# A change to a kernel

A Trainium2 kernel in Tile for eight cores. Each change is traced through the code before it is run; then its result is given, and at the end why.

## The inputs

From the reference program:

~~~python
D_MODEL = 2048
BATCH = 1
SEQ = 256
DEPTH = 1
PLE_DIM = 256
D_FF = 5632
EPS = 1e-6
MLA_HEADS = 8
QK_NOPE = 128
QK_ROPE = 64
QK_HEAD = QK_NOPE + QK_ROPE
V_HEAD = 128
Q_LORA = 512
KV_LORA = 256
ROPE_BASE = 10000.0
Q_BLOCK = 128
MLA_OUT = MLA_HEADS * V_HEAD
MLA_IN = Q_LORA + KV_LORA + QK_ROPE
RWKV_HEAD = 64
RWKV_HEADS = 16
RWKV_DIM = RWKV_HEADS * RWKV_HEAD
DECAY_LORA = 64
AAA_LORA = 64
GATE_LORA = 128
GN_EPS = 64e-5
RWKV_IN = 3 * RWKV_DIM + DECAY_LORA + AAA_LORA + GATE_LORA
D_MIX = MLA_OUT + RWKV_DIM
D_IN = MLA_IN + RWKV_IN
kernel_name = "hymba_mla_rwkv7_macaron_ple"
~~~

The reference program's inputs, by name, type and shape, before any split over the cores:

~~~text
x: bfloat16 [1, 256, 2048]
p: bfloat16 [1, 1, 256, 256]
norm_ffn1: bfloat16 [1, 2048]
w1_gate: bfloat16 [1, 2048, 5632]
w1_up: bfloat16 [1, 2048, 5632]
w1_down: bfloat16 [1, 5632, 2048]
norm_mix: bfloat16 [1, 2048]
w_in: bfloat16 [1, 2048, 4160]
q_a_norm: bfloat16 [1, 512]
w_q_b: bfloat16 [1, 512, 1536]
kv_a_norm: bfloat16 [1, 256]
w_kv_b: bfloat16 [1, 256, 2048]
q_norm: bfloat16 [1, 192]
k_norm: bfloat16 [1, 192]
mu_shift: bfloat16 [1, 3328]
w0: bfloat16 [1, 1024]
w_w2: bfloat16 [1, 64, 1024]
a0: bfloat16 [1, 1024]
w_a2: bfloat16 [1, 64, 1024]
w_g2: bfloat16 [1, 128, 1024]
k_k: bfloat16 [1, 1024]
k_a: bfloat16 [1, 1024]
r_k: bfloat16 [1, 16, 64]
ln_x_w: bfloat16 [1, 1024]
ln_x_b: bfloat16 [1, 1024]
w_out: bfloat16 [1, 2048, 2048]
norm_ffn2: bfloat16 [1, 2048]
w2_gate: bfloat16 [1, 2048, 5632]
w2_up: bfloat16 [1, 2048, 5632]
w2_down: bfloat16 [1, 5632, 2048]
norm_ple: bfloat16 [1, 2048]
w_ple_gate: bfloat16 [1, 2048, 2048]
w_ple_proj: bfloat16 [1, 256, 2048]
~~~

## The kernel

This version passes the check below. Parts that the changes do not touch are left out, as marked.

~~~python
import contextlib
import math
import numpy as np
import ml_dtypes
import concourse.bass as bass
from concourse import mybir
C8 = ("core_a", "core_b", "hbm")
BF = mybir.dt.bfloat16
HF = mybir.dt.float16
F32 = mybir.dt.float32
ALU = mybir.AluOpType
ACTF = mybir.ActivationFunctionType
# ... lines 13 to 33 left out
    I = np.eye(128)
# ... lines 35 to 64 left out
class Lazy:
    __slots__ = ("base", "chain", "idx")
    def __init__(self, base, chain=(), idx=None):
        self.base, self.chain, self.idx = base, chain, idx
# ... lines 69 to 72 left out
    def rearrange(self, *a, **k):
        return self._view("rearrange", *a, **k)
    def unsqueeze(self, *a, **k):
        return self._view("unsqueeze", *a, **k)
    def broadcast_to(self, *a, **k):
        return self._view("broadcast_to", *a, **k)
# ... lines 79 to 97 left out
    def box(self):
# ... lines 99 to 101 left out
        for n, d in enumerate(sh):
            if n >= len(i):
                r.append((0, d))
            elif isinstance(i[n], slice):
                a, b, _ = i[n].indices(d)
# ... lines 107 to 114 left out
        self.keep = False
# ... lines 116 to 129 left out
class Task:
    def __init__(self, alts):
# ... lines 132 to 135 left out
        self.at = 0
        self.end = self.eng = None
# ... lines 138 to 146 stand in the diff
    def add_any(self, alts, reads=(), writes=(), deps=(), lat=0, at=0):
        k = Task(alts)
        k.boost = self.boost
        k.lat, k.at = lat, at
        k.n = len(self.tasks)
        for d in deps:
            self.edge(d, k)
        for wr, group in ((False, reads), (True, writes)):
            for v in group:
                if not isinstance(v, Lazy):
                    continue
                b, box = v.base, v.box()
# ... lines 159 to 184 left out
    def run(self, goal):
        self.on = False
        tasks = self.tasks
        for k in reversed(tasks):
            k.prio = k.boost + k.alts[0][1] + max([s.prio + self.lag(k, k.alts[0][0], s.alts[0][0], w) for s, w in k.succ.items()], default=0)
        best = None
        rng = np.random.default_rng(1)
        for trial in range(TRIALS):
            spread = (0, 0.03, 0.08, 0.15)[trial % 4] if trial > 2 else 0
            noise = 1 + spread * rng.uniform(-1, 1, len(tasks))
            got = self.simulate(noise, spare=(2, 1, 0)[trial % 3], near=(120, 250)[trial // 3 % 2], goal=goal)
            if got is not None and (best is None or got[0] < best[0]):
                best = got
        for k, alt, fill in best[1]:
            if fill:
                self.pe_fill(fill)
            if alt[2] is not None:
                k.inst = alt[2]()
    def simulate(self, noise, spare, near, goal):
        tasks = self.tasks
# ... lines 205 to 210 left out
        slots = {}
        live = set()
        for b in users:
            if b.key is not None:
                slots.setdefault(b.key, [0.0] * b.cap)
        for b in users:
# ... lines 217 to 223 stand in the diff
                if b.key == "bank" and b not in live and b not in firsts:
                    firsts[b] = k
        free = {}
        mode = (True, True)
        npred = {k: len(k.pred) for k in tasks}
        ready = {k: {} for k in tasks}
        avail = [k for k in tasks if not k.pred]
        order = []
        room = spare
        while len(order) < len(tasks):
# ... lines 234 to 262 left out
            s0, _, a0 = min(cand, key=lambda c: (c[0], -c[1].rank))
# ... lines 264 to 293 left out
class Engine:
    POS = {"matmul", "transpose", "activation", "memset"}
    COST = {"V": (65, 1.05), "S": (70, 0.95), "G": (90, 2.5), "T": (8, 0.5), "P": (50, 0)}
    def __init__(self, sch, tag, eng, acttab):
        self.sch, self.tag, self.eng, self.acttab = sch, tag, eng, acttab
    def task(self, name, a, k):
# ... lines 300 to 310 left out
        c0, c1 = self.COST[self.tag]
        n = max(x.width() for x in lz) if self.tag != "T" else out.width()
        if self.tag == "T":
            src = k.get("lhsT", a[1] if len(a) > 1 else None)
            mode = (True, True)
            if isinstance(src, Lazy):
                if src.base.dtype == F32:
                    c1 = 2.0
# ... lines 319 to 322 left out
        half = all(x.base.dtype in (HF, BF) and x.base.key != "bank" for x in lz)
# ... lines 324 to 342 left out
def kernel(tc, ins, outs):
    nc = tc.nc
    out = outs[0]
    fillbox = []
    sch = Schedule(lambda n: fillbox[0](n))
    acttab = Lazy(Base((1, 1), F32, None))
    V, S, T, G, Q = [Engine(sch, g, e, acttab) for g, e in zip("VSTGP", (nc.vector, nc.scalar, nc.tensor, nc.gpsimd, nc.sync))]
# ... lines 350 to 353 left out
    with tc.sbuf_pool(name="sb", bufs=1) as sb, tc.psum_pool(name="ps", bufs=8) as ps, contextlib.ExitStack() as stk:
# ... lines 355 to 360 left out
        def bank(name):
            return lazy(lambda: ps, [128, 512], F32, name, "bank", 8, tag="bank")
# ... lines 363 to 369 left out
        def t(shape, dt, name, **kw):
            pers = name in PERS or kw.get("tag") in ("s4", "res", "rg", "sqr", "pay", "ssl", "ss8") or name.startswith("rs_")
            tag, bufs = kw.get("tag", name), kw.get("bufs", 1)
            late = not pers and lateb and name in LATE
            pool = sb if pers else cur[0]
            return lazy((lambda: lateb[1]) if late else (lambda: pool), shape, dt, name, (id(pool), tag), bufs, lateb[0] if late else None, **kw)
# ... lines 376 to 384 left out
        winpool = wstk.enter_context(tc.tile_pool(name="winp", bufs=1, side="right"))
        phase("ffn1")
        cb = t([128, cb_np.shape[1]], BF, "cb")
        def C(n, p0=0, p1=128):
            o, w = off[n]
            return cb[p0:p1, o:o + w]
# ... lines 391 to 400 left out
        S.dma_start(out=cb[:, 0:128], in_=cb_dram[:, 0:128])
        S.dma_start(out=rows[:], in_=r128(ins["norm_ffn1"][:, :]))
# ... lines 403 to 443 left out
        wts = {}
        GK = {1: [[2 * i, 2 * i + 1] for i in range(8)], 2: [[4 * i, 4 * i + 2] for i in range(4)] + [[4 * i + 1, 4 * i + 3] for i in range(4)]}
        chain = []
        def chained(inst, depth=4):
            if len(chain) >= depth:
                after(inst, chain[-depth])
            chain.append(inst)
            return inst
        def load_gu(n, i, fine=False):
            wg = ins["w%d_gate" % n][0].rearrange("(k p) f -> p k f", p=128)
            wu = ins["w%d_up" % n][0].rearrange("(k p) f -> p k f", p=128)
            w = t([128, 2, 2, 704], BF, "wgu", tag="wgu", bufs=7)
            k0, k1 = GK[n][i]
            for a, src in enumerate((wg, wu)):
                if fine:
                    for u, k in enumerate((k0, k1)):
                        chained(Q.dma_start(out=w[:, u, a, :], in_=src[:, k, :]))
                else:
                    Q.dma_start(out=w[:, :, a, :], in_=src[:, k0:k1 + 1:k1 - k0, :])
# ... lines 463 to 475 stand in the diff
        for i in range(8):
            if i % 2 == 0:
# ... lines 478 to 482 left out
        Q.dma_start(out=cb[:, 128:], in_=cb_dram[:, 128:])
        xo = t([128, 2, 256], BF, "xo")
        Q.dma_start(out=xo[:], in_=xr[:, :, bass.ds(pid * 256, 256)])
        wqb = t([128, 4, 192], BF, "wqb")
        Q.dma_start(out=wqb[:], in_=ins["w_q_b"][0].rearrange("(k p) f -> p k f", p=128))
        wkvb = t([128, 2, 256], BF, "wkvb")
        Q.dma_start(out=wkvb[:], in_=ins["w_kv_b"][0].rearrange("(k p) f -> p k f", p=128))
        wlo = t([128, 128], BF, "wlo")
        Q.dma_start(out=wlo[0:64, :], in_=ins["w_w2"][0])
        Q.dma_start(out=wlo[64:128, :], in_=ins["w_a2"][0])
        wg2 = t([128, 128], BF, "wg2")
        Q.dma_start(out=wg2[:], in_=ins["w_g2"][0])
        rope = t([128, 2, 64], F32, "rope")
        Q.dma_start(out=rope[:], in_=rope_dram[:, :].rearrange("p (t f) -> p t f", t=2))
        qng = t([128, 192], BF, "qng")
        kng = t([128, 192], BF, "kng")
        Q.dma_start(out=qng[:], in_=ins["q_norm"][0:1, :].broadcast_to([128, 192]))
        Q.dma_start(out=kng[:], in_=ins["k_norm"][0:1, :].broadcast_to([128, 192]))
        pt_in = t([128, 2, 256], BF, "pt_in")
        wpp = t([128, 2, 256], BF, "wpp")
        Q.dma_start(out=pt_in[:], in_=ins["p"][0, 0].rearrange("(t p) d -> p t d", p=128))
        Q.dma_start(out=wpp[:], in_=ins["w_ple_proj"][0].rearrange("(k p) f -> p k f", p=128))
        win = lazy(lambda: winpool, [128, 16, 576], BF, "win")
# ... lines 506 to 514 left out
        wout = t([128, 16, 256], BF, "wout", tag="w8")
        wple = None
# ... lines 517 to 542 left out
        V.tensor_copy(out=identf[:], in_=ident)
        cols = t([128, 48], F32, "cols")
        def col(i):
            return cols[:, i:i + 1]
# ... lines 547 to 551 left out
        for _ in range(16):
# ... lines 553 to 555 left out
        V.tensor_copy(out=cols[:, 0:16], in_=pcol[:, 0:16])
        xg = t([128, 16, 256], HF, "xg", tag="big8", bufs=2)
        ssx8 = t([128, 2, 4], F32, "ssx8")
        def prep_x(q):
            pbs = [bankbf("pxt", BF) for _ in range(2)]
            for kk in range(4):
                for tt in range(2):
                    c0 = (kk // 2) * 256 + tt * 128
# ... lines 564 to 578 left out
        def x_stats():
            ssx = t([128, 2], F32, "ssx")
            V.reduce_sum(out=ssx[:], in_=ssx8[:], axis=AX.X)
            V.tensor_scalar(out=ssx[:], in0=ssx[:], scalar1=1.0 / 2048, scalar2=EPS, op0=ALU.mult, op1=ALU.add)
            return rsqrt_small(ssx[:], 2, "x0")
        streams = [0]
# ... lines 585 to 591 stand in the diff
                        cc.wait_inc(m, n, acquire=[o])
            if sch.on:
                return sch.add("G", 300, go, [x for _, x in pairs], [d for d, _ in pairs], lat=dur - 300)
            go()
        def dumpl(name, ap):
            if sch.on:
                sch.add("X", 0, lambda: dump(name, real(ap)), [ap])
# ... lines 599 to 607 stand in the diff
        def either(calls):
            if not sch.on:
                e, name, a, k = calls[0]
                return getattr(e, name)(*a, **k)
            ts = [e.task(name, a, k) for e, name, a, k in calls]
            sch.add_any([x[0] for x in ts], ts[0][1], ts[0][2])
        def vg(name, **k):
            either([(V, name, (), k), (G, name, (), k)])
        def evac(out, in_, order="VS"):
            c = {"V": (V, "tensor_copy", (), dict(out=out, in_=in_)), "S": (S, "activation", (out, in_, ACTF.Copy), {})}
            either([c[x] for x in order])
        def scaled(out, in_, col_, order="SV"):
            kw = dict(out=out, in0=in_, scalar1=col_, scalar2=None, op0=ALU.mult)
            c = {"V": (V, "tensor_scalar", (), kw), "S": (S, "activation", (out, in_, ACTF.Copy), dict(scale=col_)), "G": (G, "tensor_scalar", (), kw)}
            either([c[x] for x in order])
        class Units:
# ... lines 624 to 626 left out
            def step(self, rc, want_prod):
# ... lines 628 to 648 left out
        def late_params(rB):
            pcol = bankbf("pcol", BF)
            T.transpose(pcol[:, 0:26], rows2[:, :], C("ident", 0, 26)[:, 0:26])
            V.tensor_copy(out=cols[:, 16:42], in_=pcol[:, 0:26])
            pxo = bankbf("pxo", BF)
            for j in range(2):
                for tt in range(2):
                    T.transpose(pxo[:, j * 256 + tt * 128: j * 256 + tt * 128 + 128], xo[:, tt, j * 128:(j + 1) * 128], ident)
            res = t([128, 2, 256], F32, "res0", tag="res", bufs=3)
# ... lines 658 to 663 stand in the diff
                self.n, self.xin = n, xin
                self.acc = None
            def start(self):
                self.acc = [bank("acc%d" % j) for j in range(6)]
            def mm(self, j, i):
# ... lines 669 to 679 stand in the diff
                if i >= 12:
                    return
# ... lines 682 to 686 left out
            def tail(self, rBx):
                acc = self.acc
                S.preload_act_table_set("silu_and_others")
                self.h = h = t([128, 6, 256], HF, "h", bufs=1)
                for j in self.KO:
                    for i in range(12, 16):
                        self.mm(j, i)
                    pp = 128 if j < 5 else 64
                    gs = t([128, 256], F32, "gs", bufs=2)
                    V.tensor_tensor(out=gs[0:pp, :], in0=acc[j][0:pp, 0:256], in1=rBx[0:pp, :], op=ALU.mult)
                    sg = t([128, 256], F32, "sg", bufs=2)
# ... lines 698 to 741 stand in the diff
                self.ssl = t([128, 2], F32, "ssl_" + name, tag="ssl")
                self.ss8 = t([128, 8, 2], F32, "ss8_" + name, tag="ss8", bufs=2)
# ... lines 744 to 799 stand in the diff
            if i in (1, 5, 8):
                prep_x({1: 1, 5: 2, 8: 3}[i])
# ... lines 802 to 804 left out
        fin = un.step(rc0, True)
        F1.tail(rB)
        rBp = fin()
        dumpl("c1", un.c[:])
        wqs = t([128, 4, 192], HF, "wqs")
        wks = t([128, 2, 256], HF, "wks")
# ... lines 811 to 819 left out
        def setup_mix():
            res = late_params(rB)
            for k in range(4):
                S.activation(wqs[:, k, :], wqb[:, k, :], ACTF.Copy, scale=col(22 + k))
            for k in range(2):
                S.activation(wks[:, k, :], wkvb[:, k, :], ACTF.Copy, scale=col(26 + k))
            G.tensor_scalar(out=omu[:, 0:5], in0=cols[:, 28:33], scalar1=-1.0, scalar2=1.0, op0=ALU.mult, op1=ALU.add)
            G.tensor_scalar(out=hw[:], in0=cols[:, 33:35], scalar1=0.5, scalar2=None, op0=ALU.mult)
            G.tensor_scalar(out=kac[:, 0:1], in0=col(36), scalar1=0.5, scalar2=None, op0=ALU.mult)
            G.tensor_scalar(out=kac[:, 1:2], in0=col(36), scalar1=-0.5, scalar2=1.0, op0=ALU.mult, op1=ALU.add)
            G.tensor_scalar(out=gqk[:], in0=col(40), scalar1=col(41), scalar2=1.0 / math.sqrt(192.0), op0=ALU.mult, op1=ALU.mult)
            G.tensor_scalar(out=blkr[:], in0=C("blk"), scalar1=col(37), scalar2=None, op0=ALU.mult)
            G.memset(epsc[:], GN_EPS * VSC * VSC)
            G.memset(ones256[:], 1.0)
            G.memset(cs[:, :, 0:1], 0.0)
            return res
# ... lines 836 to 853 stand in the diff
                    for o in range(5):
                        self.mm(o, i)
                elif i < 12:
                    for ii in range(8, 16):
                        self.last = self.mm(i - 8, ii)
# ... lines 859 to 869 stand in the diff
            wbox.append(WIn(X_))
# ... lines 871 to 881 stand in the diff
        psh, pkk, prr, pvv, pkpe = W.banks
        sch.add("P", 100, lambda: loads_mix(W.last.inst), (), [wout[:]], deps=[W.last], lat=6000)
# ... lines 884 to 888 left out
        lateb.extend([sch.add("X", 0, close_win, (), [win[:]]), None])
        sch.boost = 30000
# ... lines 891 to 897 left out
        for tt in range(2):
# ... lines 899 to 901 left out
        V.tensor_scalar(out=pj[:], in0=ppj[:].rearrange("p (t f) -> p t f", t=2), scalar1=0.5, scalar2=None, op0=ALU.mult)
        sch.boost = 0
# ... lines 904 to 912 left out
        zc = t([128, 2, 257], F32, "zc")
        G.memset(zc[:, :, 0:1], 0.0)
        zs = t([128, 3, 256], F32, "zs")
        zl = t([128, 2, 256], F32, "zl")
        def shift(dst, buf, i, c):
            zm = t([128, 256], F32, "zm", bufs=3)
            scaled(zm[:], buf[:, 0:256], col(28 + c), "SG")
# ... lines 920 to 929 stand in the diff
        dumpl("c2", un.c[:])
        shift(k_, zp[:, 1], 1, 1)
        kk2 = small("kk2", dt=BF)
        S.activation(kk2[:], k_, ACTF.Square, scale=col(35))
        pkn = bank("pkn")
        for c in range(2):
            T.matmul(pkn[:, 2 * c:2 * c + 2], lhsT=kk2[:, c * 128:(c + 1) * 128], rhs=C("blk")[:, 0:128:64], start=True, stop=True)
        rn4 = t([128, 4], F32, "rn4")
        V.tensor_scalar(out=rn4[:], in0=pkn[:, 0:4], scalar1=1e-24, scalar2=None, op0=ALU.max)
        rn = rsqrt_small(rn4[:], 4, "kk")
        rnb = small("rnb")
        evac(rnb[:].rearrange("p (a n) -> p a n", a=4), rn[:].unsqueeze(2).broadcast_to([128, 4, 64]), "SV")
# ... lines 942 to 949 stand in the diff
        sch.add("P", 100, lambda: loads_ffn2(lot.inst), deps=[lot])
        shift(zl[:, 1, :], zc[:, 1], 1, 4)
        gl = small("gl")
        S.activation(gl[:], zl[:, 1, :], ACTF.Tanh, scale=0.5)
        plw = bank("plw")
        T.matmul(plw[:, 0:256], lhsT=wlo[0:64, :], rhs=lo[0:64, :], start=True, stop=True)
        pla = bank("pla")
        T.matmul(pla[:, 0:256], lhsT=wlo[64:128, :], rhs=lo[64:128, :], start=True, stop=True)
        thw = small("thw")
        S.activation(thw[:], plw[:, 0:256], ACTF.Tanh, bias=hw[:, 0:1], scale=0.5)
        tha = small("tha")
        S.activation(tha[:], pla[:, 0:256], ACTF.Tanh, bias=hw[:, 1:2], scale=0.5)
# ... lines 962 to 970 stand in the diff
        mid = cs[:, :, 64]
        V.tensor_scalar(out=bp[:, 0:2], in0=mid, scalar1=H, scalar2=None, op0=ALU.mult)
        V.tensor_scalar(out=bp[:, 2:4], in0=mid, scalar1=-H, scalar2=None, op0=ALU.mult)
        km = small("km")
        vg("tensor_scalar", out=km[:], in0=tha[:], scalar1=kac[:, 0:1], scalar2=kac[:, 1:2], op0=ALU.mult, op1=ALU.add)
        kp = small("kp")
        vg("tensor_tensor", out=kp[:], in0=km[:], in1=k_, op=ALU.mult)
        V.tensor_tensor(out=zp[:, 2, 1:257], in0=pvv[:, 0:256], in1=rB1[:], op=ALU.mult)
        sc1 = t([128, 2], F32, "sc1")
        V.tensor_tensor(out=sc1[:, 0:1], in0=cs[:, 0, 128:129], in1=cs[:, 0, 64:65], op=ALU.subtract)
        V.tensor_copy(out=sc1[:, 1:2], in_=cs[:, 1, 64:65])
# ... lines 982 to 985 left out
        V.scalar_tensor_tensor(out=kkn[:], in0=k_, scalar=col(35), in1=prn[:, 0:256], op0=ALU.mult, op1=ALU.mult)
        b1 = small("b1")
        V.scalar_tensor_tensor(out=b1[:], in0=tha[:], scalar=1.0, in1=kkn[:], op0=ALU.add, op1=ALU.mult)
# ... lines 989 to 999 left out
        for c in range(2):
            tk = slice(c * 128, (c + 1) * 128)
# ... lines 1002 to 1010 left out
        for c in range(2):
            tk = slice(c * 128, (c + 1) * 128)
            XX[c] = t([128, 2, 128], HF, "XX%d" % c, bufs=2)
            XT[c] = t([128, 2, 128], HF, "XT%d" % c, bufs=2)
            for h in range(2):
                V.tensor_tensor(out=mA[:, 2 * c + h, :], in0=pA[c, h][:, 0:128], in1=C("mk4")[:, 0:128], op=ALU.mult)
                V.tensor_tensor(out=XX[c][:, h, :], in0=pA[c, h][:, 128:256], in1=C("lv1"), op=ALU.mult)
            vg("tensor_tensor", out=XT[c][:], in0=mA[:, 2 * c:2 * c + 2, :], in1=bc4(C("lv1T"), 2), op=ALU.mult)
# ... lines 1019 to 1026 stand in the diff
            hp = slice(64 * h, 64 * h + 64)
            pm = bank("pm")
# ... lines 1029 to 1031 left out
        def rk_mask(c, h, pm):
            V.tensor_tensor(out=mats[:, 2 * c + h, :], in0=pm[:, 0:384], in1=C("mk4")[:, 128:512], op=ALU.mult)
        def side_mla():
# ... lines 1035 to 1037 left out
            erx = t([128, 2], F32, "erx")
            V.tensor_scalar(out=erx[:], in0=X1.rcx[:], scalar1=EPS, scalar2=None, op0=ALU.mult)
# ... lines 1040 to 1048 stand in the diff
            for tt in range(2):
                S.activation(jk[:, 0:192], pq[:, tt * 192:(tt + 1) * 192], ACTF.Square, scale=r192, accum_out=ssq[:, tt:tt + 1])
            yield
            for tt in range(2):
                S.activation(jk[:, 192:320], pkv[:, tt * 256:tt * 256 + 128], ACTF.Square, scale=r192, accum_out=ssq[:, 2 + tt:3 + tt])
                S.activation(jk[:, 320:384], kpe[:, tt, :], ACTF.Square, scale=r192, accum_out=ssq[:, 4 + tt:5 + tt])
# ... lines 1055 to 1112 left out
            for qt in range(2):
                kw = 128 * (qt + 1)
# ... lines 1115 to 1118 left out
            for qt in range(2):
                kw = 128 * (qt + 1)
# ... lines 1121 to 1127 left out
            for qt in range(2):
                kw = 128 * (qt + 1)
# ... lines 1130 to 1135 left out
            for qt in range(2):
                kw = 128 * (qt + 1)
# ... lines 1138 to 1143 left out
            evac(PT[:], pP[:, 0:384].rearrange("p (a b) -> p a b", a=3), "SV")
            yield
            pom = bank("pom")
            T.matmul(pom[:, 0:128], lhsT=vtok[:, 0, :], rhs=PT[:, 0, :], start=True, stop=True)
            T.matmul(pom[:, 128:256], lhsT=vtok[:, 0, :], rhs=PT[:, 1, :], start=True, stop=False)
            T.matmul(pom[:, 128:256], lhsT=vtok[:, 1, :], rhs=PT[:, 2, :], start=False, stop=True)
# ... lines 1150 to 1156 stand in the diff
            for c in range(2):
                tk = slice(c * 128, (c + 1) * 128)
                vg("tensor_tensor", out=ar[:, c, 1, :], in0=r_[:, tk], in1=ep[:, c, 1:129], op=ALU.mult)
                vg("tensor_tensor", out=bk[:, c, 1, :], in0=kp[:, tk], in1=en[:, c, :], op=ALU.mult)
            zv = small("zv")
            scaled(v_, zp[:, 2, 0:256], col(30), "SG")
# ... lines 1163 to 1172 left out
            x1s = box["x1s"] = t([128, 2, 256], F32, "res_r2", tag="res", bufs=3)
# ... lines 1174 to 1204 left out
            t2 = box["t2"] = small("t2")
# ... lines 1206 to 1235 left out
        x1s = box["x1s"]
# ... lines 1237 to 1241 left out
        orw = small("orw", dt=HF)
        def outputs(c, po):
            tk = slice(c * 128, (c + 1) * 128)
# ... lines 1245 to 1262 left out
            V.tensor_tensor(out=orw[:, tk], in0=rsd[:], in1=box["t2"][:, tk], op=ALU.add)
        for c in range(2):
# ... lines 1265 to 1276 left out
            pu = bank("pu")
# ... lines 1278 to 1288 left out
            po = [bank("po0")] * 2 if c == 0 else [bank("po0"), bank("po1")]
            for h in range(2):
                hc = 2 * c + h
                hp = slice(64 * h, 64 * h + 64)
                o_ = po[h][hp, 0:128]
                T.matmul(o_, lhsT=Vtm(c, h), rhs=mats[:, hc, 256:384], start=True, stop=False)
                if c == 1:
# ... lines 1296 to 1320 stand in the diff
        sch.run(sch.tasks[-1])
        F2 = FFN(2, X2.xin)
        for i in range(12):
            if i == 7:
                wple = loads_ple()
            F2.step(i)
        X2.rstd()
        x2, rB2, rc2 = X2.newres, X2.rB, X2.rc
# ... lines 1329 to 1331 left out
        rBp = fin()
        x2s = rescale(x2, rB2, "r3")
# ... lines 1334 to 1337 left out
        V.reciprocal(out=ci[:], in_=un.c[:])
        pg = []
        def mk_ple(X_):
            def f(i):
                if not pg:
                    pg.extend([bank("pg0"), bank("pg1")])
                if i < 8:
                    for tt in range(2):
                        one(i, tt)
                elif i < 10:
                    for ii in range(8, 16):
# ... lines 1349 to 1357 stand in the diff
                for j in range(2):
# ... lines 1359 to 1378 stand in the diff
~~~

## The check

Each version is built for the chip and then run in the instruction-level simulator with its race detector on. The run must end, and the outputs must be finite and agree with the reference within bounds. A version can fail by a data race, a semaphore race, a deadlock, NaN or inf, wrong values, a read of memory that it has not written, or a refusal by the build. The simulator fills memory that was never written with NaN and refuses most reads of bytes that still belong to an earlier tile. Tile gives a tile its slot at its first write; tiles of one tag take their slots in the order in which the code first writes them, while other ready work may be reordered; a deadlock over slots is found when the kernel is built. The race detector takes semaphore waits and drains, with what follows from them, as order. Queue order serves between TensorE's matmuls and transposes, except in the row-tile case below; on another engine it does not order a compute instruction's write after an earlier compute instruction's read, whatever the distance. It also counts as data races, when nothing orders them, two engines on one PSUM bank and 32-partition quadrant, reads included; two matmuls from different row tiles of one tiling mode into one bank and quadrant; and two Pool instructions in which different Q7 cores both read or both write the same 16 partitions, the cores being counted from each operand's start partition. A wait on an engine's compute instruction covers its earlier compute instructions. Most reads of SBUF or PSUM bytes last written under another tensor's name are refused, padding included.

## Change 1, to the kernel above

~~~diff
--- before.py
+++ after.py
@@ -138,9 +138,10 @@
 class Schedule:
     def __init__(self, pe_fill):
         self.on = False
-        self.boost = 0
+        self.boost = self.turn = 0
         self.pe_fill = pe_fill
     def begin(self):
+        self.turn += 1
         self.on, self.tasks, self.hist, self.bankw = True, [], {}, {}
     def add(self, eng, dur, fn, reads=(), writes=(), deps=(), lat=0, at=0):
         return self.add_any([(eng, dur, fn)], reads, writes, deps, lat, at)
@@ -217,7 +218,7 @@
             if b.key is not None and b.tile is not None:
                 slots[b.key].pop()
                 live.add(b)
-        slots["bank"].pop()
+        slots.setdefault("bank", [0.0] * 8).pop()
         firsts = {}
         for k in tasks:
             for b in k.bases:
@@ -463,13 +464,18 @@
             wts.setdefault((n, "gu"), []).append(w)
         def load_wd(n, i, fine=False):
             wdd = ins["w%d_down" % n][0]
-            kk = 128 if i < 5 else 64
             w = t([128, 2048], BF, "wd", tag="wd", bufs=6)
-            if fine:
+            if i == 5:
+                wv, sv = [x.rearrange("p (a b c) -> p a b c", a=2, b=2) for x in (w[:], wdd)]
                 for u in range(2):
-                    chained(Q.dma_start(out=w[0:kk, u * 1024:(u + 1) * 1024], in_=wdd[i * 128:i * 128 + kk, u * 1024:(u + 1) * 1024]))
+                    d = Q.dma_start(out=wv[u * 64:u * 64 + 64, :, u], in_=sv[640:704, :, u])
+                    if fine:
+                        chained(d)
+            elif fine:
+                for u in range(2):
+                    chained(Q.dma_start(out=w[:, u * 1024:(u + 1) * 1024], in_=wdd[i * 128:i * 128 + 128, u * 1024:(u + 1) * 1024]))
             else:
-                Q.dma_start(out=w[0:kk, :], in_=wdd[i * 128:i * 128 + kk, :])
+                Q.dma_start(out=w[:], in_=wdd[i * 128:i * 128 + 128, :])
             wts.setdefault((n, "d"), []).append(w)
         region = contextlib.ExitStack()
         region.enter_context(tc.manual_schedule())
@@ -585,7 +591,7 @@
         def coll(pairs, dur, **pattern):
             def go():
                 outs_, ins_ = real([d for d, _ in pairs]), real([x for _, x in pairs])
-                streams.append(streams[-1] ^ 1)
+                streams.append((streams[-1] + 1) % 4)
                 with tc.collective(replica_groups=RG, shared_outs=outs_, sems=len(pairs), stream=streams[-1]) as cc:
                     incs = [cc.remote_dma_broadcast_einops(o, i, remote_sem=m, **pattern) for o, i, m in zip(outs_, ins_, cc.sems)]
                     for o, n, m in zip(outs_, incs, cc.sems):
@@ -599,9 +605,9 @@
             else:
                 dump(name, real(ap))
         def pe_fill(n):
-            if len(fillbox) == 1:
+            if len(fillbox) < 1 + sch.turn:
                 fillbox.append(bank("pwarm"))
-            pz = fillbox[1]
+            pz = fillbox[sch.turn]
             for _ in range(n):
                 T.matmul(pz[:, 0:128], lhsT=wz[:, 0:128], rhs=wz[:, 0:128], start=True, stop=True)
         fillbox.append(pe_fill)
@@ -658,6 +664,8 @@
             V.scalar_tensor_tensor(out=res[:], in0=pxo[:, 0:512].rearrange("p (j t) -> p j t", j=2), scalar=US,
                                    in1=rB[:].unsqueeze(1).broadcast_to([128, 2, 256]), op0=ALU.mult, op1=ALU.mult)
             return res
+        def t2(ap):
+            return ap.rearrange("p (c t) -> p c t", c=2)
         class FFN:
             KO = [5, 0, 1, 2, 3, 4]
             def __init__(self, n, xin):
@@ -669,11 +677,11 @@
                 acc, xin = self.acc, self.xin
                 k, w = GK[self.n][i // 2][i % 2], wts[(self.n, "gu")][i // 2][:, i % 2]
                 if j < 5:
-                    T.matmul(acc[j][:, 0:256], lhsT=w[:, 0, j * 128:(j + 1) * 128], rhs=xin(k), start=i == 0, stop=i == 15, skip_group_check=True)
-                    T.matmul(acc[j][:, 256:512], lhsT=w[:, 1, j * 128:(j + 1) * 128], rhs=xin(k), start=False, stop=i == 15, skip_group_check=True)
+                    T.matmul(t2(acc[j][:, 0:256]), lhsT=w[:, 0, j * 128:(j + 1) * 128], rhs=xin(k), start=i == 0, stop=i == 15, skip_group_check=True)
+                    T.matmul(t2(acc[j][:, 256:512]), lhsT=w[:, 1, j * 128:(j + 1) * 128], rhs=xin(k), start=False, stop=i == 15, skip_group_check=True)
                 else:
-                    T.matmul(acc[5][0:64, 0:256], lhsT=w[:, 0, 640:704], rhs=xin(k), start=i == 0, stop=i == 15)
-                    T.matmul(acc[5][64:128, 0:256], lhsT=w[:, 1, 640:704], rhs=xin(k), start=i == 0, stop=i == 15)
+                    T.matmul(t2(acc[5][0:64, 0:256]), lhsT=w[:, 0, 640:704], rhs=xin(k), start=i == 0, stop=i == 15)
+                    T.matmul(t2(acc[5][64:128, 0:256]), lhsT=w[:, 1, 640:704], rhs=xin(k), start=i == 0, stop=i == 15)
             def step(self, i):
                 if self.acc is None:
                     self.start()
@@ -698,44 +706,64 @@
                     S.activation(sg[0:pp, :], gs[0:pp, :], ACTF.Silu)
                     u = acc[j][:, 256:512] if j < 5 else acc[5][64:128, 0:256]
                     V.tensor_tensor(out=h[0:pp, j, :], in0=u, in1=sg[0:pp, :], op=ALU.mult)
+                    if j == 5:
+                        V.tensor_tensor(out=h[64:128, 5, :], in0=u, in1=sg[0:64, :], op=ALU.mult)
             def alloc(self):
-                self.part = [t([128, 8, 256], HF, "part%d" % j, tag="s4", bufs=7) for j in range(2)]
-                self.recv = [t([128, 8, 256], HF, "recv%d" % j, tag="s4", bufs=7) for j in range(2)]
-            def down(self, jj, ss, rBp):
-                wd, h, KO = wts[(self.n, "d")], self.h, self.KO
-                pds = [bank("pd") for s in ss]
-                def one(pd, s, k):
-                    pp = 128 if k < 5 else 64
+                self.part = [t([128, 8, 256], HF, "part0", tag="s4", bufs=7), t([128, 2, 8, 128], HF, "part1", tag="s4", bufs=7)]
+                self.recv = [t([128, 8, 256], HF, "recv0", tag="s4", bufs=7), t([128, 2, 8, 128], HF, "recv1", tag="s4", bufs=7)]
+            def prod(self, o, s, j, k, th, start, stop):
+                m = 2 * s + j
+                p = slice(0, 128) if k < 5 else (slice(0, 64) if m // 4 % 2 == 0 else slice(64, 128))
+                T.matmul(o, lhsT=wts[(self.n, "d")][k][p, m * 128:(m + 1) * 128], rhs=self.h[p, k, th], start=start, stop=stop, skip_group_check=True)
+            def down0(self, rBp):
+                pds = [bank("pd") for _ in range(4)]
+                al = slice(0, 256)
+                def one(b, u, k):
+                    self.prod(pds[b][:, u * 256:(u + 1) * 256], 2 * b + u, 0, k, al, k == 5 and u == 0, k == 4)
+                for b in (0, 2):
                     for u in range(2):
-                        m = 2 * (s + u) + jj
-                        T.matmul(pd[:, u * 256:(u + 1) * 256], lhsT=wd[k][0:pp, m * 128:(m + 1) * 128], rhs=h[0:pp, k, :],
-                                 start=k == KO[0] and u == 0, stop=k == KO[5], skip_group_check=True)
-                for pd, s in zip(pds, ss):
-                    one(pd, s, KO[0])
-                if len(ss) == 4:
-                    for pd, s in zip(pds[:2], ss[:2]):
-                        for k in KO[1:5]:
-                            one(pd, s, k)
-                for pd, s in zip(pds, ss):
-                    if not (len(ss) == 4 and s < 4):
-                        for k in KO[1:5]:
-                            one(pd, s, k)
-                    one(pd, s, KO[5])
-                    V.tensor_tensor(out=self.part[jj][:, s:s + 2, :], in0=pd[:].rearrange("p (u t) -> p u t", u=2),
+                        for i in range(2):
+                            one(b + i, u, 5)
+                for b in range(2):
+                    for k in range(4):
+                        for u in range(2):
+                            one(b, u, k)
+                for b in range(4):
+                    if b > 1:
+                        for k in range(4):
+                            for u in range(2):
+                                one(b, u, k)
+                    for u in range(2):
+                        one(b, u, 4)
+                    V.tensor_tensor(out=self.part[0][:, 2 * b:2 * b + 2, :], in0=pds[b][:].rearrange("p (u t) -> p u t", u=2),
                                     in1=rBp[:].unsqueeze(1).broadcast_to([128, 2, 256]), op=ALU.mult)
-            def send(self, jj):
-                r, p = self.recv[jj], self.part[jj]
-                coll([(r[:], p[:])], 3000, rearrange="R p S f -> S p R f")
-            def sum8(self, j):
+                coll([(self.recv[0][:], self.part[0][:])], 2600, rearrange="R p S f -> S p R f")
+            def down1(self, c, rBp):
+                pds = [bank("pd") for _ in range(2)]
+                tk = slice(c * 128, (c + 1) * 128)
+                def one(b, q, k, start=False):
+                    self.prod(pds[b][:, q * 128:(q + 1) * 128], 4 * b + q, 1, k, tk, start, k == 4)
+                for q in range(4):
+                    one(0, q, 5, q == 0)
+                    one(1, (q + 2) % 4, 5, q == 0)
+                for b in range(2):
+                    for k in range(5):
+                        for q in range(4):
+                            one(b, q, k)
+                    V.tensor_tensor(out=self.part[1][:, c, 4 * b:4 * b + 4, :], in0=pds[b][:].rearrange("p (q t) -> p q t", q=4),
+                                    in1=rBp[:, tk].unsqueeze(1).broadcast_to([128, 4, 128]), op=ALU.mult)
+                coll([(self.recv[1][:, c], self.part[1][:, c])], 2400, rearrange="R p S f -> S p R f")
+            def sum8(self, c=None):
                 pu = bank("psum8")
+                n = 256 if c is None else 128
                 for r in range(8):
-                    T.matmul(pu[:, 0:256], lhsT=C("half"), rhs=self.recv[j][:, r, :], start=r == 0, stop=r == 7)
-                return pu[:, 0:256]
+                    T.matmul(pu[:, 0:n], lhsT=C("half"), rhs=self.recv[0][:, r, :] if c is None else self.recv[1][:, c, r, :], start=r == 0, stop=r == 7)
+                return pu[:, 0:n]
         class Exchange:
             def __init__(self, resid, gcol, name):
                 self.resid, self.gcol, self.name = resid, gcol, name
                 self.newres = t([128, 2, 256], F32, "res_" + name, tag="res", bufs=3)
-                self.allg = [t([128, 8, 256], HF, "allg%d" % j, tag="s4", bufs=7) for j in range(2)]
+                self.allg = [t([128, 2, 8, 128], HF, "allg%d" % j, tag="s4", bufs=7) for j in range(2)]
                 self.rg = t([128, 2, 256], F32, "rg_" + name, tag="rg")
                 self.sqs = t([128, 2, 256], BF, "sq_" + name, tag="sqr")
                 self.pay = t([128, 2, 256], HF, "pay_" + name, tag="pay", bufs=2)
@@ -744,56 +772,54 @@
                 for j in range(2):
                     S.activation(self.rg[:, j, :], resid[:, j, :], ACTF.Copy, scale=gcol(j))
             def xin(self, k):
-                return self.allg[k % 2][:, k // 2, :]
-            def piece(self, j, pu):
-                V.scalar_tensor_tensor(out=self.pay[:, j, :], in0=pu, scalar=self.gcol(j), in1=self.rg[:, j, :], op0=ALU.mult, op1=ALU.add)
-                V.tensor_tensor(out=self.newres[:, j, :], in0=pu, in1=self.resid[:, j, :], op=ALU.add)
-                S.activation(self.sqs[:, j, :], self.newres[:, j, :], ACTF.Square)
-                if j == 0:
-                    a = self.allg[0]
-                    coll([(a[:], self.pay[:, 0, :])], 2400, repeat="R p f -> S p R f")
-            def finish(self):
-                pss = bank("pss")
-                for tt in range(2):
-                    for jj in range(2):
-                        T.matmul(pss[:, tt:tt + 1], lhsT=self.sqs[:, jj, tt * 128:(tt + 1) * 128], rhs=C("ones")[:, 0:1], start=jj == 0, stop=jj == 1)
-                V.tensor_copy(out=self.ssl[:], in_=pss[:, 0:2])
-                a, ss8 = self.allg[1], self.ss8
-                coll([(a[:], self.pay[:, 1, :]), (ss8[:], self.ssl[:])], 2400, repeat="R p f -> S p R f")
+                return self.allg[k % 2][:, :, k // 2, :]
+            def piece(self, j, c0, c1, pu):
+                tk = slice(c0 * 128, c1 * 128)
+                V.scalar_tensor_tensor(out=self.pay[:, j, tk], in0=pu, scalar=self.gcol(j), in1=self.rg[:, j, tk], op0=ALU.mult, op1=ALU.add)
+                V.tensor_tensor(out=self.newres[:, j, tk], in0=pu, in1=self.resid[:, j, tk], op=ALU.add)
+                S.activation(self.sqs[:, j, tk], self.newres[:, j, tk], ACTF.Square)
+            def send(self, parts, stats=False):
+                pairs = [(self.allg[j][:, c], self.pay[:, j, c * 128:(c + 1) * 128]) for j, c in parts]
+                if stats:
+                    pss = bank("pss")
+                    for tt in range(2):
+                        for jj in range(2):
+                            T.matmul(pss[:, tt:tt + 1], lhsT=self.sqs[:, jj, tt * 128:(tt + 1) * 128], rhs=C("ones")[:, 0:1], start=jj == 0, stop=jj == 1)
+                    V.tensor_copy(out=self.ssl[:], in_=pss[:, 0:2])
+                    pairs.append((self.ss8[:], self.ssl[:]))
+                coll(pairs, 2100, repeat="R p f -> S p R f")
             def rstd(self):
                 rcx = self.rcx = t([128, 2], F32, "rcx")
                 V.reduce_sum(out=rcx[:], in_=self.ss8[:].rearrange("p r t -> p t r"), axis=AX.X)
                 V.scalar_tensor_tensor(out=rcx[:], in0=rcx[:], scalar=1.0 / 2048, in1=un.epc[:], op0=ALU.mult, op1=ALU.add)
                 self.rc = rsqrt_small(rcx[:], 2, self.name)
                 self.rB = bcast_cols(self.rc, self.name)
-        def ffn_exchange(F, resid, gcol, name, rBp, step, rstd_after=11, hook=None, pre=None, record=None):
+        def ffn_exchange(F, resid, gcol, name, rBp, step, hook=None, pre=None, record=None):
             F.alloc()
-            F.down(0, [0, 2, 4, 6], rBp)
-            F.send(0)
+            F.down0(rBp)
             if resid is None:
                 resid = pre()
             X_ = Exchange(resid, gcol, name)
-            F.down(1, [0, 2], rBp)
-            X_.piece(0, F.sum8(0))
-            F.down(1, [4, 6], rBp)
-            F.send(1)
-            if record:
-                sch.begin()
-                record(X_, F)
+            F.down1(0, rBp)
+            X_.piece(0, 0, 2, F.sum8())
+            X_.send([(0, 0), (0, 1)])
+            F.down1(1, rBp)
+            sch.begin()
+            record(X_, F)
             nx = step(X_)
-            for i in range(0, 5):
+            X_.piece(1, 0, 1, F.sum8(0))
+            X_.send([(1, 0)])
+            for i in range(8):
                 nx(i)
-            X_.piece(1, F.sum8(1))
-            nx(5)
-            X_.finish()
+            X_.piece(1, 1, 2, F.sum8(1))
+            X_.send([(1, 1)], True)
             if hook:
                 hook(X_)
-            for i in range(6, 12):
+            X_.rstd()
+            for i in range(8, 12):
                 nx(i)
-                if i == rstd_after:
-                    X_.rstd()
             return X_
-        F1 = FFN(1, lambda k: xg[:, k, :])
+        F1 = FFN(1, lambda k: t2(xg[:, k, :]))
         prep_x(0)
         for i in range(12):
             F1.step(i)
@@ -836,18 +862,23 @@
         korder2 = list(range(0, 16, 2)) + list(range(1, 16, 2))
         class WIn:
             def __init__(self, X_):
-                self.x = X_.xin
+                self.x = X_
                 self.banks = None
             def mm(self, o, i):
                 if self.banks is None:
                     self.banks = [bank("win%d" % j) for j in range(5)]
                 k = korder2[i]
                 b = self.banks[o]
+                a = self.x.allg[k % 2]
                 if o < 4:
                     c0 = (0, 320, 192, 448)[o]
-                    return T.matmul(b[:, 0:256], lhsT=win[:, k, c0:c0 + 128], rhs=self.x(k), start=i == 0, stop=i == 15)
+                    if i < 8:
+                        return T.matmul(t2(b[:, 0:256]), lhsT=win[:, k, c0:c0 + 128], rhs=self.x.xin(k), start=i == 0, stop=False, skip_group_check=True)
+                    for c in range(2):
+                        m = T.matmul(b[:, c * 128:(c + 1) * 128], lhsT=win[:, k, c0:c0 + 128], rhs=a[:, c, k // 2, :], start=False, stop=i == 15, skip_group_check=True)
+                    return m
                 for tt in range(2):
-                    T.matmul(b[:, tt * 64:(tt + 1) * 64], lhsT=self.x(k)[:, tt * 128:(tt + 1) * 128], rhs=win[:, k, 128:192],
+                    T.matmul(b[:, tt * 64:(tt + 1) * 64], lhsT=a[:, tt, k // 2, :], rhs=win[:, k, 128:192],
                              start=i == 0 and tt == 0, stop=i == 15, skip_group_check=True)
             def __call__(self, i):
                 if i < 8:
@@ -859,11 +890,12 @@
                     if i == 8:
                         send_z(self.banks[0])
         tiny = t([128, 2], F32, "tiny")
-        zall = t([128, 8, 256], HF, "zall", tag="s4", bufs=7)
+        zall = t([128, 2, 8, 128], HF, "zall", tag="s4", bufs=7)
         def send_z(psh):
             zsh = t([128, 256], HF, "zsh")
-            S.activation(zsh[:], psh[:, 0:256], ACTF.Copy)
-            coll([(zall[:], zsh[:])], 2400, repeat="R p f -> S p R f")
+            for c in range(2):
+                evac(zsh[:, c * 128:(c + 1) * 128], psh[:, c * 128:(c + 1) * 128], "SV")
+                coll([(zall[:, c], zsh[:, c * 128:(c + 1) * 128])], 2000, repeat="R p f -> S p R f")
             S.preload_act_table_set("exp_and_others")
         wbox = []
         def mk_win(X_):
@@ -871,11 +903,12 @@
             return wbox[0]
         def rec_start(X_, F):
             sch.add("X", 0, None, (), [X_.allg[0][:]])
-            sch.add("X", 0, None, (), [F.recv[1][:]], at=4600)
+            sch.add("X", 0, None, (), [F.recv[1][:, 0]], at=400)
+            sch.add("X", 0, None, (), [F.recv[1][:, 1]], at=3200)
             for k in range(16):
                 sch.add("X", 0, None, (), [win[:, k]], at=0 if k % 2 == 0 else (3000 if k < 8 else 7500))
         phase("mix")
-        X1 = ffn_exchange(F1, None, lambda j: col(16 + j), "x1", rBp, mk_win, rstd_after=8, pre=lambda: setup_mix(), record=rec_start)
+        X1 = ffn_exchange(F1, None, lambda j: col(16 + j), "x1", rBp, mk_win, pre=lambda: setup_mix(), record=rec_start)
         x1, rB1, rc1 = X1.newres, X1.rB, X1.rc
         W = wbox[0]
         dumpl("x1", x1[:])
@@ -920,10 +953,10 @@
             V.scalar_tensor_tensor(out=dst, in0=buf[:, 1:257], scalar=omu[:, c:c + 1], in1=zm[:], op0=ALU.mult, op1=ALU.add)
         r_, k_, v_ = zs[:, 0, :], zs[:, 1, :], zs[:, 2, :]
         G.tensor_scalar(out=qngs[:, 128:192], in0=qng[:, 128:192], scalar1=1.0 / math.sqrt(192.0), scalar2=None, op0=ALU.mult)
-        zsq = t([128, 6, 256], BF, "zsq")
-        for a, b in ((0, 4), (4, 6)):
-            kw = dict(out=zsq[:, a:b], in0=zall[:, a:b], in1=zall[:, a:b], op=ALU.mult)
-            either([(V, "tensor_tensor", (), kw), (G, "tensor_tensor", (), kw), (S, "activation", (zsq[:, a:b], zall[:, a:b], ACTF.Square), {})])
+        zsq = t([128, 2, 6, 128], BF, "zsq")
+        for c in range(2):
+            kw = dict(out=zsq[:, c], in0=zall[:, c, 0:6], in1=zall[:, c, 0:6], op=ALU.mult)
+            either([(V, "tensor_tensor", (), kw), (G, "tensor_tensor", (), kw), (S, "activation", (zsq[:, c], zall[:, c, 0:6], ACTF.Square), {})])
         V.tensor_tensor(out=zp[:, 1, 1:257], in0=pkk[:, 0:256], in1=rB1[:], op=ALU.mult)
         V.tensor_tensor(out=zp[:, 0, 1:257], in0=prr[:, 0:256], in1=rB1[:], op=ALU.mult)
         c2row = un.step(rc1, False)()
@@ -942,8 +975,8 @@
         prn = bank("prn")
         for c in range(2):
             T.matmul(prn[:, c * 128:(c + 1) * 128], lhsT=rnb[:, c * 128:(c + 1) * 128], rhs=identf[:], start=True, stop=True)
-        vg("tensor_tensor", out=zc[:, 0, 1:257], in0=zall[:, 6, :], in1=rB1[:], op=ALU.mult)
-        vg("tensor_tensor", out=zc[:, 1, 1:257], in0=zall[:, 7, :], in1=rB1[:], op=ALU.mult)
+        vg("tensor_tensor", out=t2(zc[:, 0, 1:257]), in0=zall[:, :, 6, :], in1=t2(rB1[:]), op=ALU.mult)
+        vg("tensor_tensor", out=t2(zc[:, 1, 1:257]), in0=zall[:, :, 7, :], in1=t2(rB1[:]), op=ALU.mult)
         lo = t([128, 256], HF, "lo")
         shift(lo[:], zc[:, 0], 0, 3)
         lot = S.activation(lo[0:64, :], lo[0:64, :], ACTF.Tanh)
@@ -962,9 +995,9 @@
         pq, pkv = bank("pq"), bank("pkv")
         for tt in range(2):
             for k in range(4):
-                T.matmul(pq[:, tt * 192:(tt + 1) * 192], lhsT=zall[:, k, tt * 128:(tt + 1) * 128], rhs=wqs[:, k, :], start=k == 0, stop=k == 3)
+                T.matmul(pq[:, tt * 192:(tt + 1) * 192], lhsT=zall[:, tt, k, :], rhs=wqs[:, k, :], start=k == 0, stop=k == 3)
             for k in range(2):
-                T.matmul(pkv[:, tt * 256:(tt + 1) * 256], lhsT=zall[:, 4 + k, tt * 128:(tt + 1) * 128], rhs=wks[:, k, :], start=k == 0, stop=k == 1)
+                T.matmul(pkv[:, tt * 256:(tt + 1) * 256], lhsT=zall[:, tt, 4 + k, :], rhs=wks[:, k, :], start=k == 0, stop=k == 1)
         for c in range(2):
             V.tensor_tensor_scan(out=cs[:, c, 1:129], data0=ones256[:], data1=thw[:, c * 128:(c + 1) * 128], initial=0.0, op0=ALU.add, op1=ALU.add)
         bp = t([128, 4], F32, "bp")
@@ -1019,8 +1052,10 @@
             for x in (XX[c], XT[c]):
                 vg("tensor_tensor", out=x[:], in0=x[:], in1=bc4(identh, 2), op=ALU.add)
         oall = [t([128, 8, 256], HF, "oall0", tag="s4", bufs=7), t([128, 2, 8, 128], HF, "oall1", tag="s4", bufs=7)]
-        def send_o(om, orw):
-            coll([(oall[0][:], om[:])] + [(oall[1][:, c], orw[:, c * 128:(c + 1) * 128]) for c in range(2)], 2400, repeat="R p f -> S p R f")
+        def send_o(om):
+            coll([(oall[0][:], om[:])], 2600, repeat="R p f -> S p R f")
+        def send_r(c, orw):
+            coll([(oall[1][:, c], orw[:, c * 128:(c + 1) * 128])], 2100, repeat="R p f -> S p R f")
         gt = small("gt")
         box = {}
         def rk_rest(c, h):
@@ -1040,9 +1075,9 @@
             pst4 = bank("pst4")
             for tt in range(2):
                 for k in range(4):
-                    T.matmul(pst4[:, tt:tt + 1], lhsT=zsq[:, k, tt * 128:(tt + 1) * 128], rhs=C("mean")[:, 0:1], start=k == 0, stop=k == 3)
+                    T.matmul(pst4[:, tt:tt + 1], lhsT=zsq[:, tt, k, :], rhs=C("mean")[:, 0:1], start=k == 0, stop=k == 3)
                 for k in range(2):
-                    T.matmul(pst4[:, 2 + tt:3 + tt], lhsT=zsq[:, 4 + k, tt * 128:(tt + 1) * 128], rhs=C("mean")[:, 1:2], start=k == 0, stop=k == 1)
+                    T.matmul(pst4[:, 2 + tt:3 + tt], lhsT=zsq[:, tt, 4 + k, :], rhs=C("mean")[:, 1:2], start=k == 0, stop=k == 1)
             ssq = t([128, 6], F32, "ssq")
             jk = t([128, 384], BF, "jk")
             r192 = 1.0 / math.sqrt(192.0)
@@ -1150,7 +1185,7 @@
             yield
             om = small("om", dt=HF)
             V.tensor_tensor(out=om[:], in0=pom[:, 0:256], in1=c2row[:], op=ALU.mult)
-            box["om"] = om
+            send_o(om)
             dumpl("om", om[:])
         def side_rwkv():
             shift(r_, zp[:, 0], 0, 0)
@@ -1296,25 +1331,21 @@
                     T.matmul(o_, lhsT=st[hp, :], rhs=ars[hp, 1, :], start=False, stop=False)
                 T.matmul(o_, lhsT=U[:, hc, :], rhs=mats[:, hc, 0:128], start=False, stop=True)
             outputs(c, po)
+            send_r(c, orw)
         S.preload_act_table_set("silu_and_others")
         dumpl("orw", orw[:])
         pwo = [bank("pwo0"), bank("pwo1")]
-        def wo_mm(i, j):
-            for c in range(2):
+        for j in range(2):
+            for k in range(8):
+                T.matmul(pwo[j][:, 0:256], lhsT=wout[:, k, j * 128:(j + 1) * 128], rhs=oall[0][:, k, :], start=k == 0, stop=False, skip_group_check=True)
+        X2 = Exchange(x1s, lambda j: col(18 + j), "x2")
+        for c in range(2):
+            tk = slice(c * 128, (c + 1) * 128)
+            for j in range(2):
                 for k in range(8):
-                    if i == 0 and c == 0:
-                        T.matmul(pwo[j][:, 0:256], lhsT=wout[:, k, j * 128:(j + 1) * 128], rhs=oall[0][:, k, :], start=k == 0, stop=False, skip_group_check=True)
-                    elif i == 1:
-                        T.matmul(pwo[j][:, c * 128:(c + 1) * 128], lhsT=wout[:, 8 + k, j * 128:(j + 1) * 128], rhs=oall[1][:, c, k, :], start=False, stop=k == 7, skip_group_check=True)
-        X2 = Exchange(x1s, lambda j: col(18 + j), "x2")
-        send_o(box["om"], orw)
-        wo_mm(0, 0)
-        wo_mm(0, 1)
-        wo_mm(1, 0)
-        X2.piece(0, pwo[0][:, 0:256])
-        wo_mm(1, 1)
-        X2.piece(1, pwo[1][:, 0:256])
-        X2.finish()
+                    T.matmul(pwo[j][:, tk], lhsT=wout[:, 8 + k, j * 128:(j + 1) * 128], rhs=oall[1][:, c, k, :], start=False, stop=k == 7, skip_group_check=True)
+                X2.piece(j, c, c + 1, pwo[j][:, tk])
+            X2.send([(0, c), (1, c)], c == 1)
         for v in (X2.allg[0], X2.allg[1], X2.ss8, X2.newres, un.c, un.epc, pj):
             v.base.keep = True
         sch.add("X", 0, None, [X2.allg[1][:]])
@@ -1349,9 +1380,9 @@
                         one(ii, i - 8)
             def one(i, tt):
                 k = korder2[i]
-                T.matmul(pg[tt][:, 0:256], lhsT=X_.xin(k)[:, tt * 128:(tt + 1) * 128], rhs=wple[:, k, :], start=i == 0, stop=i == 15)
+                T.matmul(pg[tt][:, 0:256], lhsT=X_.allg[k % 2][:, tt, k // 2, :], rhs=wple[:, k, :], start=i == 0, stop=i == 15)
             return f
-        x3t = t([128, 2, 256], F32, "x3t", tag="t2k", bufs=3)
+        x3t = t([128, 2, 256], F32, "x3t", bufs=1)
         def x3_rows(X_):
             px3 = bank("px3")
             for tt in range(2):
@@ -1359,20 +1390,29 @@
                     T.transpose(px3[:, tt * 256 + j * 128:tt * 256 + j * 128 + 128], X_.newres[:, j, tt * 128:(tt + 1) * 128], identf[:])
             for tt in range(2):
                 V.scalar_tensor_tensor(out=x3t[:, tt, :], in0=px3[:, tt * 256:(tt + 1) * 256], scalar=ci[:, tt:tt + 1], in1=pj[:, tt, :], op0=ALU.mult, op1=ALU.add)
-        X3 = ffn_exchange(F2, x2s, lambda j: col(20 + j), "x3", rBp, mk_ple, rstd_after=7, hook=x3_rows)
+        def rec3(X_, F):
+            sch.add("X", 0, None, (), [X_.allg[0][:]])
+            sch.add("X", 0, None, (), [F.recv[1][:, 0]], at=400)
+            sch.add("X", 0, None, (), [F.recv[1][:, 1]], at=3200)
+        X3 = ffn_exchange(F2, x2s, lambda j: col(20 + j), "x3", rBp, mk_ple, hook=x3_rows, record=rec3)
         x3, rc3 = X3.newres, X3.rc
         dumpl("x3", x3[:])
         oout = t([128, 2, 256], BF, "oout")
         hrc = t([128, 2], F32, "hrc")
         V.tensor_scalar(out=hrc[:], in0=rc3[:], scalar1=0.5, scalar2=None, op0=ALU.mult)
-        gth = t([128, 2, 256], F32, "gth", tag="t2k", bufs=3)
+        gth = t([128, 2, 256], F32, "gth", bufs=1)
         for tt in range(2):
             S.activation(gth[:, tt, :], pg[tt][:, 0:256], ACTF.Tanh, scale=hrc[:, tt:tt + 1])
             V.tensor_tensor(out=gth[:, tt, :], in0=gth[:, tt, :], in1=pj[:, tt, :], op=ALU.mult)
             V.tensor_tensor(out=oout[:, tt, :], in0=gth[:, tt, :], in1=x3t[:, tt, :], op=ALU.add)
         oal = [t([128, 8, 256], BF, "oall%d" % i, tag="s4", bufs=7) for i in range(2)]
         outr = out[0].rearrange("(t p) (r f) -> p t r f", p=128, r=8)
-        coll([(oal[tt][:], oout[:, tt, :]) for tt in range(2)], 0, repeat="R p f -> S p R f")
+        for tt in range(2):
+            coll([(oal[tt][:], oout[:, tt, :])], 2100, repeat="R p f -> S p R f")
+        for v in oal:
+            v.base.keep = True
+        sch.add("X", 0, None, [oal[0][:], oal[1][:]])
+        sch.run(sch.tasks[-1])
         for tt in range(2):
             Q.dma_start(out=outr[:, tt], in_=oal[tt][:])
         region.close()
~~~

### Trace

1. Hunks in order.
- `Schedule`: adds `turn`, raised by `begin`; `slots.setdefault("bank", [0.0] * 8)`.
- `load_wd`: chunk 5 of `wd` is now folded over both partition halves by two DMAs.
- `coll`: stream index modulo 4. `pe_fill`: one `pwarm` bank per turn.
- `t2` view; `acc` outputs become two-run views. `tail`: an extra write of `h[64:128, 5]`.
- `alloc`, `prod`, `down0`, `down1`, `sum8`: new down projection, 4 `pd` banks then 2 per token half; `part1` and `recv1` are `[128, 2, 8, 128]`.
- `Exchange`: `allg` is `[128, 2, 8, 128]`; `piece` and `send` work per token half. `ffn_exchange` records on every call.
- `WIn`, `zall`, `zsq`, `pq`, `pkv`, `pst4`, `zc`: re-indexed to `[c][k]`.
- `send_o` and `send_r` split; `pwo` accumulates per half; the `pg` reads are re-indexed; `x3t` and `gth` get tags of their own; the output `coll` is split and run by the scheduler.

2. `turn` and `fillbox`. Could `fillbox[sch.turn]` pick the wrong entry? `fillbox` starts with `pe_fill` at index 0. The first `begin` gives turn 1: length 1 < 2, so `pwarm` is appended at index 1. The second gives turn 2: length 2 < 3, appended at index 2, provided turn 1 filled at least once. Calls at turn 0 would pick the function itself, but the visible caller is `run`, which comes after `begin`. Whether turn 1 fills depends on the left-out part of the simulation. No failure follows from the printed lines.

3. `load_wd` chunk 5. The view `p (a b c)` with a=2, b=2 gives c=512. For u=0 partitions 0..63 get columns 0..511 and 1024..1535; for u=1 partitions 64..127 get 512..1023 and 1536..2047. The rows are `sv[640:704]` in both cases. The reader uses columns `m*128` and picks partitions 0..63 when `m // 4 % 2 == 0`. m=0..3 are columns 0..511, lower half; m=4..7 are columns 512..1023, upper half; m=8..11 start at 1024, lower; m=15 ends at 2047, upper. Every element read was loaded under `wd`. This closes by the column arithmetic.

4. `h[64:128, 5, :]`. The new line reads `u = acc[5][64:128, 0:256]` in PSUM and `sg[0:64, :]` in SBUF. That is one PSUM input and one SBUF input, so the two-SBUF-input hang condition in the Trainium skill's VectorE page does not apply. The output is SBUF, and the upper half of `h` for chunk 5 is written before `down0` starts. The lower half comes from the line above it with pp=64. Closed.

5. `down0`, row tiles. `prod` with k=5 contracts over 64 partitions, starting at 0 or 64, so it runs on row tile 0 or row tile 64. Do two row tiles meet in one bank? There j=0 and s=2b+u, hence m=4b+2u. For b=0: m=0, 2, lower. b=1: m=4, 6, upper. b=2: m=8, 10, lower. b=3: m=12, 14, upper. Each of the four banks sees a single row tile. The loop `one(b + i, u, 5)` alternates between banks 0 and 1, then 2 and 3, so tiles that overlap have different banks. `start` is set only for u=0, and u=1 finds cleared bits and overwrites. k=0..4 use all 128 rows, a different tiling mode. Closed.

6. `down1`, the same question. Here j=1 and s=4b+q, so m=8b+2q+1. For b=0: q=0 gives m=1, lower; q=1 gives m=3, lower; q=2 gives m=5, 5//4=1, upper; q=3 gives m=7, upper. For b=1: m=9 and 11 give 2, lower; m=13 and 15 give 3, upper. So each bank takes both row tiles.
The issue order from `one(0, q, 5, q == 0)` and `one(1, (q + 2) % 4, 5, q == 0)` is:
- q=0: bank 0 columns 0..127, tile 0; bank 1 columns 256..383, tile 64.
- q=1: bank 0 columns 128..255, tile 0; bank 1 columns 384..511, tile 64.
- q=2: bank 0 columns 256..383, tile 64; bank 1 columns 0..127, tile 0.
- q=3: bank 0 columns 384..511, tile 64; bank 1 columns 128..255, tile 0.
Within each pair the banks differ. Between trips q=1 and q=2, however, bank 0 goes from tile 0 to tile 64, with one matmul between them, and bank 1 goes from 64 to 0.

7. Does anything order these? The outputs are `pds[b][:, ...]`, all 128 partitions, so all four quadrants are shared. Disjoint columns do not help: the PSUM page of the Trainium skill says that two TensorE writes from different row tiles of one tiling mode into one bank and quadrant collide, at four or more fp32 columns with error 1004. Each write here has 128 columns. Both are 64-row matmuls onto all 128 partitions, so the tiling mode is the same. Queue order is not enough across row tiles, and the code has no wait or drain: the eight calls are direct `T.matmul` calls, before `sch.begin()`. Between these two TensorE instructions only queue order is given. The first matmul's `start` flag also clears bits for the whole bank, and the later tile's accumulation relies on that. The question is followed to a failure: bank 0, q=1 against q=2.

8. Could operand waits order them by chance? Both read `wts[...][5]` and `self.h[..., 5, tk]`, which the q=0 trip and `down0` already used. A wait there concerns an earlier producer and not the preceding matmul. The only wait tied to bank reuse is at each bank's first write. No completion of the q=1 matmul is awaited.

9. Remaining places. `sum8` per half reads `recv[1][:, c]`, filled by the collective for that c. `WIn.mm` splits its k≥8 writes per c with `start=False`; the same bank and full rows serve, so queue order holds. `zall[:, c]` is sent per half and read as `zall[:, tt, k, :]`, with matching indices. `pwo` half 1 is written while `piece` reads half 0 of the same bank; dependency tracking covers same-bank pairs on two engines. `oall[1]` half c is sent after `outputs(c, po)`. `x3t` and `gth` now take two slots of 2 KiB a partition instead of the three of tag `t2k`, so they do not grow space; the total cannot be formed.

10. Weighing. No visible line leads the build to refuse or to a slot cycle: the `s4` tag keeps 7 slots. The fault in `down1` occurs on every schedule, since the calls are in fixed order outside the scheduler, and it is met in the first FFN. The forecast is a data race: a PSUM bank conflict between row tiles 0 and 64 in the `pd` banks of `down1`.

Verdict before the run: it fails with a data race (chance of passing: 6 in 100).

### Result

The version failed with a data race.

~~~text
concourse.bass_interp.WorkerRaceCondition: Worker process crashed during simulation: 1 (exit code 1), 2 (exit code 1), 3 (exit code 1), 4 (exit code 1), 5 (exit code 1), 6 (exit code 1), 7 (exit code 1), 8 (exit code 1)
Worker 1 raised bass_rust.PsumBankConflict: PSUM bank conflict (core 0): PE WRITE(pd_703) and the earlier PE WRITE(pd_703) both use PSUM bank 0, partitions 0-31, and nothing orders them: the earlier instruction is PE instruction #596 and engine PE is only synchronized with PE instructions through #484. PSUM collision: two Tensor Engine matmuls from different row tiles (stationary operands at SBUF partitions 0 and 64, tiling mode 64x128) write the same PSUM bank quadrant (partitions 0-127 and 0-127) without ordering. The PE array runs different row tiles of one tiling mode concurrently; on trn2 [cut]
Prior Instruction I-707 :  PE Matmult out=[dt.float32@pd_703_set+128:[[512, 128], [1, 128]]] in=[dt.float16@h_502_set+1280:[[1536, 64], [1, 128]], dt.bfloat16@wd_161_set+384:[[2048, 64], [1, 128]]] start_tensor_calc=False stop_tensor_calc=False tile_size=(64, 128) tile_position=(0, 0) ldweights=False  layer=timed_kernel
Current Instruction I-709 :  PE Matmult out=[dt.float32@pd_703_set+256:[[512, 128], [1, 128]]] in=[dt.float16@h_502_set+99584:[[1536, 64], [1, 128]], dt.bfloat16@wd_161_set+131712:[[2048, 64], [1, 128]]] start_tensor_calc=False stop_tensor_calc=False tile_size=(64, 128) tile_position=(64, 0) ldweights=False  layer=timed_kernel
Prior Instruction Traceback:
File "kernel.py", line 911, in kernel
X1 = ffn_exchange(F1, None, lambda j: col(16 + j), "x1", rBp, mk_win, pre=lambda: setup_mix(), record=rec_start)
File "kernel.py", line 803, in ffn_exchange
F.down1(0, rBp)
File "kernel.py", line 747, in down1
one(0, q, 5, q == 0)
~~~

## Trying a fix

Steps 6 and 7 found this: instructions I-707 and I-709 are q=1 and q=2 in bank 0 of `down1`, at stationary partitions 0 and 64. The repair must give each `pd` bank one row tile; folding chunk 5 by `m // 8` does so in `down0` too.

~~~diff
--- before.py
+++ after.py
@@ -467,7 +467,6 @@
             w = t([128, 2048], BF, "wd", tag="wd", bufs=6)
             if i == 5:
-                wv, sv = [x.rearrange("p (a b c) -> p a b c", a=2, b=2) for x in (w[:], wdd)]
                 for u in range(2):
-                    d = Q.dma_start(out=wv[u * 64:u * 64 + 64, :, u], in_=sv[640:704, :, u])
+                    d = Q.dma_start(out=w[u * 64:u * 64 + 64, u * 1024:(u + 1) * 1024], in_=wdd[640:704, u * 1024:(u + 1) * 1024])
                     if fine:
                         chained(d)
@@ -714,5 +713,5 @@
             def prod(self, o, s, j, k, th, start, stop):
                 m = 2 * s + j
-                p = slice(0, 128) if k < 5 else (slice(0, 64) if m // 4 % 2 == 0 else slice(64, 128))
+                p = slice(0, 128) if k < 5 else (slice(0, 64) if m < 8 else slice(64, 128))
                 T.matmul(o, lhsT=wts[(self.n, "d")][k][p, m * 128:(m + 1) * 128], rhs=self.h[p, k, th], start=start, stop=stop, skip_group_check=True)
             def down0(self, rBp):
@@ -721,8 +720,8 @@
                 def one(b, u, k):
                     self.prod(pds[b][:, u * 256:(u + 1) * 256], 2 * b + u, 0, k, al, k == 5 and u == 0, k == 4)
-                for b in (0, 2):
+                for b in range(2):
                     for u in range(2):
                         for i in range(2):
-                            one(b + i, u, 5)
+                            one(b + 2 * i, u, 5)
                 for b in range(2):
                     for k in range(4):
~~~

In `down1`, bank 0 takes m=1 to 7 from partitions 0 to 63 and bank 1 takes m=9 to 15 from 64 to 127. In `down0`, banks 0 and 1 are lower, 2 and 3 upper. Loaded columns match every read, and no space changes. Only the order of first writes to the four banks moves. Everything after the first `down1` is still unrun, collectives on four streams included, so a hidden race remains the main risk. Chance of passing: 69 in 100.

The patched version passed the check.

The run confirms the cause: with one row tile per `pd` bank the whole check passes. The patched version was not run on a chip. The patch cures the fault and adds no wait. Neighbouring chunk-5 matmuls still alternate row tiles in different banks, so no part of the change is given up. "Only the order of first writes to the four banks moves" is too narrow: the `w` layout and the row tiles of several products move too. "The repair must give each `pd` bank one row tile" is too strict: a wait between the writes of the two row tiles would also order them. No printed line needs the same mend.

## Why change 1 failed

The rule that decides is in the message, and the Trainium skill's PSUM page states it too: different row tiles of one tiling mode may not write one bank and quadrant unordered. Before the change, chunk 5 lay in partitions 0 to 63 of `wd` and `h` for every product (`pp = 128 if k < 5 else 64`), so its matmuls all ran on one row tile.

A chip can be harmed: where two such writes overlap in time, the PSUM page gives error 1004 at four or more fp32 columns, and these matmuls write 128. This kernel itself was not run on one.

The trace in hindsight. Steps 6 and 7 decided it. Step 5 holds for the change as first written: m = 4b + 2u gives each bank of `down0` a single half.

One step has a slip that does not touch the verdict. Step 9 says that `WIn.mm` splits its k≥8 writes per c. The code tests `i`, with `k = korder2[i]`, so the split writes are those with i≥8, which are the odd k.

Step 2 left open whether turn 1 fills, which depends on left-out simulation lines. The patched version keeps that code, so its pass settles the doubt for the check. The same pass settles the `s4`, `x3t` and `gth` space and slot doubts of steps 9 and 10. Step 8's claim that bank-reuse waits come only at a bank's first write was a guess about the builder; the message's "nothing orders them" confirms the conclusion for this pair.

To carry over. When matmuls of one tiling mode contract over fewer than 128 rows and take their operands from different start partitions, tabulate for every PSUM bank and quadrant which row tile each write uses, and require a single row tile there unless a wait or drain separates the writes.
